# A change to a kernel

A Trainium2 kernel in raw Bass. Each change is traced through the code before it is run; then its result is given, and at the end why.

## The inputs

From the reference program:

~~~python
D_MODEL = 1024
BATCH = 1
SEQ = 1024
DEPTH = 1
DEC_BATCH = 8
DEC_SEQ = 4
PAST_LEN = 8192
PAGE_SIZE = 128
PLE_DIM = 256
GDN_WIDTH = D_MODEL // 2
GDN_HEAD_DIM = 128
GDN_HEADS = GDN_WIDTH // GDN_HEAD_DIM
GDN_QKV_DIM = 3 * GDN_WIDTH
GDN_CONV = 4
GDN_CHUNK = 64
SC_WIDTH = D_MODEL - GDN_WIDTH
SC_CONV = 3
D_FF = 4 * D_MODEL
EPS = 1e-6
OFF_QKV = 0
OFF_A = OFF_QKV + GDN_QKV_DIM
OFF_B = OFF_A + GDN_HEADS
OFF_Z = OFF_B + GDN_HEADS
OFF_SC_B = OFF_Z + GDN_WIDTH
OFF_SC_C = OFF_SC_B + SC_WIDTH
OFF_SC_H = OFF_SC_C + SC_WIDTH
IN_DIM = OFF_SC_H + SC_WIDTH
kernel_name = "hymba_gdn_shortconv_decode_step"
_drawn_inputs = setup_inputs
def setup_inputs(seed: int = 0) -> dict:
    key = jax.random.key(seed)
    ks = jax.random.split(key, 24)
    f32 = jnp.float32
    nrm = lambda k_, shape, scale: jax.random.normal(k_, shape, f32) * scale
    gain = lambda k_, shape: 1.0 + 0.02 * jax.random.normal(k_, shape, f32)
    a_init = jax.random.uniform(ks[10], (DEPTH, GDN_HEADS), f32, 1.0, 16.0)
    dt = jnp.exp(jax.random.uniform(ks[11], (DEPTH, GDN_HEADS), f32, np.log(1e-3), np.log(1e-1)))
    return {
        "x_prompt": nrm(ks[0], (BATCH, SEQ, D_MODEL), 1.0),
        "x_sample": nrm(ks[1], (DEC_BATCH, DEC_SEQ, D_MODEL), 1.0),
        "state_gdn_conv": nrm(ks[2], (DEPTH, DEC_BATCH, GDN_CONV - 1, GDN_QKV_DIM), 1.0),
        "state_gdn": nrm(ks[3], (DEPTH, DEC_BATCH, GDN_HEADS, GDN_HEAD_DIM, GDN_HEAD_DIM), 0.3),
        "state_sc_conv": nrm(ks[4], (DEPTH, DEC_BATCH, SC_CONV - 1, SC_WIDTH), 1.0),
        "p_prompt": nrm(ks[5], (DEPTH, BATCH, SEQ, PLE_DIM), 1.0),
        "p_sample": nrm(ks[6], (DEPTH, DEC_BATCH, DEC_SEQ, PLE_DIM), 1.0),
        "norm_mix": gain(ks[7], (DEPTH, D_MODEL)),
        "w_in": nrm(ks[8], (DEPTH, D_MODEL, IN_DIM), D_MODEL ** -0.5),
        "w_conv_qkv": nrm(ks[9], (DEPTH, GDN_CONV, GDN_QKV_DIM), GDN_CONV ** -0.5),
        "a_log": jnp.log(a_init),
        "dt_bias": dt + jnp.log(-jnp.expm1(-dt)),
        "w_gdn_norm": gain(ks[12], (DEPTH, GDN_HEAD_DIM)),
        "w_conv_sc": nrm(ks[13], (DEPTH, SC_CONV, SC_WIDTH), SC_CONV ** -0.5),
        "w_out": nrm(ks[14], (DEPTH, D_MODEL, D_MODEL), D_MODEL ** -0.5),
        "norm_mlp": gain(ks[15], (DEPTH, D_MODEL)),
        "w_up": nrm(ks[16], (DEPTH, D_MODEL, D_FF), D_MODEL ** -0.5),
        "w_down": nrm(ks[17], (DEPTH, D_FF, D_MODEL), D_FF ** -0.5),
        "norm_ple": gain(ks[18], (DEPTH, D_MODEL)),
        "w_ple_gate": nrm(ks[19], (DEPTH, D_MODEL, D_MODEL), D_MODEL ** -0.5),
        "w_ple_proj": nrm(ks[20], (DEPTH, PLE_DIM, D_MODEL), PLE_DIM ** -0.5),
        "norm_f": gain(ks[21], (D_MODEL,)),
    }
def setup_inputs(seed=0):
    import zlib
    import numpy as np
    out = dict(_drawn_inputs(seed))
    spreads = {}
    factors = {'w_gdn_norm': 8.0, 'norm_mlp': 3.749, 'norm_ple': 8.0, 'norm_f': 2.747}
    for name, (base, spread) in spreads.items():
        noise = np.random.default_rng([zlib.crc32(name.encode()), seed]).standard_normal(out[name].shape)
        drawn = base * np.exp(spread * noise) if base else spread * noise
        out[name] = jnp.asarray(drawn.astype(out[name].dtype))
    for name, factor in factors.items():
        out[name] = (out[name] * factor).astype(out[name].dtype)
    return out
~~~

## The kernel

This version passes the check below. Parts that the changes do not touch are left out, as marked.

~~~python
import concourse.bass as bass
from concourse import mybir
from contextlib import ExitStack
P = 128
D = 1024
KD = D // P
TP = 1024
NB = 8
NT = 4
TS = NB * NT
T = TP + TS
TH = T // 3
# ... lines 13 to 16 left out
NQ = QKV // P
SCW = D - GW
NSC = SCW // P
CW = 4
SW = 3
PAD = CW - 1
SEG = PAD + NT
PRE = PAD + TP + NB * SEG
# ... lines 25 to 41 left out
U_QKV, U_V, U_Z, U_SC, U_OUT = 1, 1 + 2 * H, 1 + NQ, 1 + NQ + NSC, 1 + NQ + 4 * NSC
# ... lines 43 to 81 left out
class Signals:
    def __init__(self, sem):
# ... lines 84 to 101 left out
        self.mm_done = sem("mm_done")
        self.evacuated = sem("evacuated")
# ... lines 104 to 107 left out
        self.chain = sem("chain")
# ... lines 109 to 111 left out
        self.state_put = sem("state_put")
        self.conv_step = sem("conv_step")
        self.silu_made = sem("silu_made")
        self.state_saved = sem("state_saved")
# ... lines 116 to 178 left out
        self.ab_mm = sem("ab_mm")
        self.ab_kept = sem("ab_kept")
# ... lines 181 to 205 left out
        self.r_chain = sem("r_chain")
# ... lines 207 to 212 left out
def trunk(nc, x_p, x_s, st_qkv, st_gdn, st_sc, p_p, p_s, norm_mix, w_in, w_cq, a_log, dt_bias, w_gn, w_cs,
# ... lines 214 to 217 left out
    MUL, ADD, SUB, MAX, MIN = ALU.mult, ALU.add, ALU.subtract, ALU.max, ALU.min
# ... lines 219 to 229 left out
    with ctx:
        def sb(name, shape, dt=f32, scope=ctx):
            return scope.enter_context(nc.sbuf_tensor(name, shape, dt))
        def sem(name):
            return ctx.enter_context(nc.semaphore(name))
        act_hi = sb("act_hi", [P, KD, T], f32r)
        act_lo = sb("act_lo", [P, KD, T], f32r)
# ... lines 237 to 241 left out
        r_b = sb("r_b", [P, T])
# ... lines 243 to 257 left out
        qkv = sb("qkv", [P, NQ, T], scope=mixer)
# ... lines 259 to 265 left out
        pre = [sb(f"pre{i}", [P, PRE], scope=mixer) for i in range(2)]
# ... lines 267 to 280 left out
        st_O = sb("st_O", [P, NQ, PAD * (NB + 1)], scope=mixer)
# ... lines 282 to 298 left out
        st_T = sb("st_T", [P, NQ, PAD * NB], scope=first)
# ... lines 300 to 315 left out
        S = sb("S", [P, H, P], scope=mixer)
# ... lines 317 to 319 left out
        u_hi = [sb(f"u_hi{i}", [P, FC, T], f32r, scope=tail) for i in range(2)]
        u_lo = [sb(f"u_lo{i}", [P, FC, T], f32r, scope=tail) for i in range(2)]
        xres = sb("xres", [P, KD, T], scope=tail)
        ssq = sb("ssq", [P, T], scope=tail)
        tm = [sb(f"tm{i}", [P, TH], scope=tail) for i in range(2)]
        sq = [sb(f"sq{i}", [P, TH], scope=tail) for i in range(2)]
        tail.close()
        late = ExitStack()
        qkv_room = sb("qkv_room", [P, NQ, T], scope=late)
        x_col = [sb(f"x_col{i}", [P, T], scope=late) for i in range(2)]
        late.close()
        ple = ExitStack()
        p_hi = sb("p_hi", [P, KP, T], f32r, scope=ple)
        p_lo = sb("p_lo", [P, KP, T], f32r, scope=ple)
        p_tok = [sb(f"p_tok{t}", [P, PLE], scope=ple) for t in range(NTT + 1)]
        gate = sb("gate", [P, H, T], scope=ple)
        y_tok = [sb(f"y_tok{i}", [P, D], scope=ple) for i in range(3)]
        ple.close()
        pg = [ctx.enter_context(nc.psum_tensor(f"pg{i}", [P, 512], f32)) for i in range(3)]
# ... lines 339 to 347 left out
        sm = Signals(sem)
# ... lines 349 to 352 left out
        def cols(n):
            return slice(n * TH, (n + 1) * TH)
# ... lines 355 to 360 left out
        def samples(ap):
            return ap[:, PAD + TP:PRE].rearrange("p (b s) -> p b s", s=SEG)
        def sample_cv(ap):
            return samples(ap)[:, :, 0:NT]
# ... lines 365 to 379 left out
                MLP_ORDER.append(("up", _c + 1))
            MLP_ORDER.append(("down", _c))
        LAST_TILES = (range(0, 2), range(2, 5), range(5, NTT + 1))
        def last_product(hf, g):
            return (g // 3, g % 3) if hf == 0 else (g % 4, g // 4)
        WIDE = 2 * P
# ... lines 386 to 392 stand in the diff
        A, R = bk[0:3], bk[3:5]
        def chunk(c):
            return slice(c * P, (c + 1) * P)
        def unit_kind(b):
            if b < U_Z:
                return "kqv"[(b - U_QKV) // H], (b - U_QKV) % H
# ... lines 399 to 438 left out
        def sample_heads(a):
            return qkv[:, a * H:(a + 1) * H, TP:T]
        def by_head():
            return pre[1][:, PAD:PAD + TP].rearrange("p (h i m) -> p h i m", h=H, m=TS)
        def placed():
            pitch = pre[1][:, :].ap[0][0]
            return bass.AP(pre[1], PAD, [[pitch, P], [TS * NB, H], [TS + NT, NB], [1, NT]])
        def by_token(ap):
            return ap.rearrange("p (h b t) -> p h b t", h=H, t=NT)
# ... lines 448 to 455 left out
        def _(sp):
# ... lines 457 to 461 left out
            def load_in(b):
                if b < U_OUT:
                    load_w(b, 0, win_v[:, :, offset(b):offset(b) + P], KD)
                else:
                    x = b - U_OUT
                    load_w(b, 0, wout_v[:, :, x * P:(x + 1) * P], KD)
            for t in range(NTT + 1):
                src = x_p[0, t * P:(t + 1) * P, :] if t < NTT else x_s.rearrange("b t d -> (b t) d")
                sp.dma_start(x_tok[t][0:tokens(t), :], src).then_inc(x_loaded[t], 16)
                if t == 0:
                    sp.dma_start(n_mix[:, :], norm_mix[0].rearrange("(k p) -> p k", p=P),
# ... lines 473 to 481 stand in the diff
            load(dtb[:, :], dt_bias.to_broadcast([P, H]))
            for w in range(CW):
                load(cq_w[:, :, w], w_cq[0, w].rearrange("(j p) -> p j", p=P))
            load_in(U_QKV + 1)
            for w in range(SW):
                load(cs_w[:, :, w], w_cs[0, w].rearrange("(j p) -> p j", p=P))
# ... lines 488 to 491 left out
            for b in range(U_QKV + 2, U_F + 2):
                load_in(b)
# ... lines 494 to 496 left out
            def load_xcol(x, j):
                for b in range(4):
                    f = slice(j * P + 32 * b, j * P + 32 * b + 32)
                    dst = x_col[x][32 * b:32 * b + 32, :]
                    sp.dma_start(dst[:, 0:TP].rearrange("i (q j) -> i q j", j=32),
                                 x_p[0, :, f].rearrange("(q i) j -> i q j", i=32)).then_inc(xcol_in[x], 16)
                    sp.dma_start(dst[:, TP:T], x_s.rearrange("b t d -> (b t) d")[:, f]).then_inc(xcol_in[x], 16)
            def load_y(half, part, count):
                sp.wait_ge(sm.y_spilled, 16 * (NSC - 1))
                sp.wait_ge(sm.r_vec, 4 * (count - 1))
                for i in range(NSC - 1):
                    sp.dma_start(qkv[:, 2 * H + i, part], y_dram[i * P:(i + 1) * P, part]).then_inc(yt_loaded[half], 16)
            for k, c, l, a, e in PLAN:
                if k == "begin":
# ... lines 511 to 515 left out
                    load_in(U_F + 2)
                elif k == "y" and c == 1 and l == 4:
                    sp.wait_ge(sm.chain, CHAIN_G)
                    sp.wait_ge(sm.state_put, NQ)
# ... lines 520 to 522 left out
                elif k == "s_kk" or k == "s_xt" or k == "s_y":
# ... lines 524 to 527 left out
                    sp.dma_start(oc_p[0, 0, :, f], flat(buf)[0:PAD, :]).then_inc(sm.states_out, 16)
                    sp.dma_start(oc_s[0, :, :, f].rearrange("b w f -> (b w) f"),
                                 flat(buf)[PAD:PAD * (NB + 1), :]).then_inc(sm.states_out, 16)
                elif k == "vturn" and c == 0:
# ... lines 532 to 541 left out
                    sp.dma_start(qkv[:, H:2 * H, TP:T], z_dram[:, :, TP:T].rearrange("h p t -> p h t")) \
# ... lines 543 to 554 left out
                if k == "kturn":
# ... lines 556 to 558 left out
                    sp.dma_start(qkv[:, H:2 * H, chunk(c)], z_dram[:, :, chunk(c)].rearrange("h p t -> p h t")) \
                        .then_inc(zc_in[c % 2], 16)
                if k == "vturn" and c == NTT - 2:
                    load_y(0, slice(0, TP - 2 * P), NTT - 2)
                if k == "sum" and c == NTT - 1:
                    load_y(1, slice(TP - 2 * P, T), NTT)
# ... lines 565 to 568 left out
                for b, n in thirds(a, e):
                    if n == 2 and b + 3 < U_OUT + 2:
                        load_in(b + 3)
# ... lines 572 to 590 left out
            for hf in range(2):
# ... lines 592 to 596 left out
                if hf == 0:
                    sp.wait_ge(sm.mm_done, 12 * U_PLE)
# ... lines 599 to 609 left out
        def _(pe):
            mm, turn = nc.tensor.matmul, nc.tensor.transpose
            def products(bank, terms):
                for i, (w, a) in enumerate(terms):
                    last = mm(pg[bank][:, 0:TH], w, a, start=i == 0, stop=i == len(terms) - 1)
                return last
            def group(b, p, q, s, bank, terms):
                if 12 * b + q - 2 * s > 0:
                    pe.wait_ge(sm.evacuated, twelfths(b, p, q - 2 * s))
                products(bank, terms).then_inc(sm.mm_done, s)
            def panel_ready(b, p):
                pe.wait_ge(sm.w_lo_made, at(b + 1, p, 2))
            def parts(slot, kt, d, hi, lo, n):
                wh = w_hi[slot][:, :, :].rearrange("p (k d) m -> p k d m", k=kt)
                wl = w_lo[slot][:, :, :].rearrange("p (k d) m -> p k d m", k=kt)
                out = []
                for k in range(kt):
                    out += [(wh[:, k, d, :], hi[:, k, cols(n)]), (wh[:, k, d, :], lo[:, k, cols(n)]),
# ... lines 628 to 638 stand in the diff
                for d in range(per):
                    for n in range(3):
                        if ready is not None and d == 0:
                            pe.wait_ge(*ready(n))
                        if banks_out is not None and d == 0:
                            pe.wait_ge(sm.evacuated, banks_out[n])
                        s = 4 // per
                        group(b, p, (3 * d + n) * s, s, n, parts(b % 2, kt, d, hi, lo, n))
# ... lines 647 to 649 left out
            for t in range(NTT + 1):
# ... lines 651 to 655 left out
                        pe.wait_ge(sm.xw_made, i - 3)
                    for k in range(4):
                        f = slice((4 * hf + k) * P, (4 * hf + k + 1) * P)
                        last = turn(bk[i % 4][:, k * P:k * P + n], x_tok[t][0:n, f], ident[0:n, 0:n])
                    last.then_inc(sm.x_turned, 1)
                if t in (4, 7):
# ... lines 662 to 669 stand in the diff
            for j in range(NSC):
# ... lines 671 to 682 stand in the diff
            mm(bk[1][:, :], ones[:, :], AT[1][:, :, :], start=True, stop=True)
            mm(bk[2][:, 0:TS], ones[0:TS, :], X[0][0:TS, 0, 0:TS], start=True, stop=True).then_inc(sm.r_chain, 1)
            pe.wait_ge(sm.ab_kept, 3)
            for t in range(NTT + 1):
                last = turn(bk[3][0:tokens(t), t * AB:(t + 1) * AB], qkv[0:AB, 0, t * P:t * P + tokens(t)],
                            ident[0:AB, 0:AB])
            last.then_inc(sm.ab_turned, 1)
            first_group(2)
# ... lines 691 to 694 left out
            for b in range(U_QKV + 1, U_F):
                unit(b, 0, KD, act_hi, act_lo, then=row_turn if b == U_F - 2 else None)
                if b == U_F - 3:
                    pe.wait_ge(sm.chain, CHAIN_LOG_A)
                    pe.wait_ge(sm.masks_made, MASKS)
                    pe.wait_ge(sm.r_chain, 9)
# ... lines 701 to 704 left out
            def fill(a, e):
                for i in range(a, e):
# ... lines 707 to 709 left out
                    if r == 0:
                        if n == 0:
                            panel_ready(b, 0)
                        pe.wait_ge(sm.evacuated, 12 * b + 4 * n - 8)
                    k, r = divmod(r, 3)
                    w = (w_hi, w_hi, w_lo)[r][b % 2][:, k, :]
                    last = mm(pg[n][:, 0:TH], w, (act_hi, act_lo, act_hi)[r][:, k, cols(n)],
                              start=k == 0 and r == 0, stop=k == KD - 1 and r == 2)
                    if k == KD - 1 and r == 2:
                        last.then_inc(sm.mm_done, 4)
# ... lines 720 to 723 left out
            def old_state(c):
# ... lines 725 to 729 left out
                per_head(lambda h, v: mm(obank(c)[:, v], S[:, h, :], qkv[:, h, chunk(c)], start=h == 0, stop=False)) \
# ... lines 731 to 739 left out
            for k, c, l, a, e in PLAN:
                x = c % 2
                s = c // 2 % 2
                if k == "kk":
# ... lines 744 to 751 left out
                    per_head(lambda h, v: mm(A[x][:, v], qkv[:, H + h, chunk(c)], qkv[:, H + h, chunk(c)],
                                             start=True, stop=True)).then_inc(sm.kk_mm, 1)
                elif k == "kq":
# ... lines 755 to 757 left out
                    per_head(lambda h, v: mm(A[2][:, v], qkv[:, H + h, chunk(c)], qkv[:, h, chunk(c)],
# ... lines 759 to 803 left out
                elif k == "vturn":
# ... lines 805 to 809 left out
                    per_head(lambda h, v: turn(A[x][:, v], qkv[:, 2 * H + h, chunk(c)], ident[:, :])) \
                        .then_inc(sm.vt_mm, 1)
                elif k == "into" and c > 0:
                    pe.wait_ge(sm.s_updated, 4 * c)
                    per_head(lambda h, v: mm(R[1][:, v], qkv[:, H + h, chunk(c)], S[:, h, :], start=True, stop=True)) \
# ... lines 815 to 923 left out
            def out_unit(x, i):
                b = U_OUT + x
                panel_ready(b, i)
                for n in range(3):
                    group(b, i, 4 * n, 4, n, parts(b % 2, KD, 0, act_hi, act_lo, n))
            panel_ready(U_OUT, 0)
# ... lines 930 to 932 left out
            for n in range(3):
                pe.wait_ge(sm.evacuated, 12 * U_OUT + 4 * n - 8)
                for i, k in enumerate(MIX_ORDER):
                    pe.wait_ge(sm.mix_lo_d, KD * n + i + 1)
                    terms = ((w_hi, act_hi), (w_hi, act_lo), (w_lo, act_hi))
                    for r, (w, m) in enumerate(terms):
                        last = mm(pg[n][:, 0:TH], w[U_OUT % 2][:, k, :], m[:, k, cols(n)],
                                  start=i == r == 0, stop=i == KD - 1 and r == 2)
                last.then_inc(sm.mm_done, 4)
# ... lines 942 to 945 left out
            def sum_squares():
                for n in range(3):
                    last = mm(bk[n][:, 0:TH], ones[:, :], ssq[:, cols(n)], start=True, stop=True)
                last.then_inc(sm.rms_mm, 1)
            def mlp_sums():
                pe.wait_ge(sm.ssq_added, 2 + 3 * KD)
                pe.wait_ge(sm.evacuated, 12 * U_MLP)
# ... lines 953 to 967 left out
            for kind, c in MLP_ORDER:
                u = up_unit(c) if kind == "up" else down_unit(c)
                if kind == "up" and c == 0:
                    for i in range(FC // 2):
                        for x in range(2):
                            unit(u + x, i, KD, act_hi, act_lo, lambda n: (sm.split_lo, KD * (n + 1)),
                                 then=mlp_sums if i == x == 0 else None)
                elif kind == "up":
                    pe.wait_ge(sm.evacuated, 12 * u - 2)
                    with pe.Fori(0, FC // 2) as i:
                        for x in range(2):
                            unit(u + x, i, KD, act_hi, act_lo, lambda n: (sm.split_lo, KD * (n + 1)))
# ... lines 980 to 984 left out
            for hf in range(2):
                u = U_PLE + 5 * hf
                for i in range(2):
                    for x in range(2):
                        unit(u + x, i, KD, act_hi, act_lo, lambda n: (sm.split_lo, 3 * KD + KD * (n + 1)),
# ... lines 990 to 1012 left out
            panel_ready(b, 0)
            for g in range(12):
                d, n = last_product(1, g)
                group(b, 0, g, 1, g % 3, parts(b % 2, KP, d, p_hi, p_lo, n))
# ... lines 1017 to 1021 left out
        def _(act):
            def op(out, in_, func, **kw):
                return nc.scalar.activation(out, in_, func, **kw)
            def split_w(b, p):
                if isinstance(p, int) and b + 2 * p == 2:
                    act.wait_ge(sm.ab_mm, 3)
                elif b >= 2:
                    act.wait_ge(sm.mm_done, twelfths(b - 1, p, 0))
                act.wait_ge(raw_in[b % 2], at(16 * (b // 2 + 1), p, 16))
                act.wait_ge(sm.consts_made, 3)
                op(w_hi[b % 2][:, :, :], w_raw[b % 2][:, :, :], ACT.Copy).then_inc(sm.w_hi_made, 1)
            def unit_done(b, p):
                if b + 2 + (2 * p if isinstance(p, int) else 0) < N_UNITS:
                    split_w(b + 2, p)
# ... lines 1036 to 1042 left out
                    .then_inc(sm.x_squared, 1)
            act.wait_ge(sm.consts_made, 3)
            for t in range(NTT + 1):
                n = tokens(t)
                for hf in range(2):
                    i = 2 * t + hf
# ... lines 1049 to 1056 stand in the diff
                square(t)
            act.wait_ge(sm.x_squared, NTT + 1)
            op(r_tok[:, :], r_tok[:, :], ACT.Sqrt, scale=1.0 / D, bias=eps[:, 0:1]).then_inc(sm.r_chain, 1)
            act.wait_ge(sm.st_turned, 1)
            op(st_T[:, :, :], bk[4][:, 0:288].rearrange("p (j b) -> p j b", j=NQ), ACT.Copy).then_inc(sm.st_ready, 1)
            op(sc_T[:, :, :], bk[4][:, 288:352].rearrange("p (j b) -> p j b", j=NSC), ACT.Copy) \
                .then_inc(sm.st_ready, 1)
            split_w(2, 0)
            act.wait_ge(sm.r_chain, 6)
            op(r_b[:, 0:512], bk[0][:, :], ACT.Copy).then_inc(sm.r_chain, 1)
            op(r_b[:, 512:TP], bk[1][:, :], ACT.Copy).then_inc(sm.r_chain, 1)
            op(r_b[:, TP:T], bk[2][:, 0:TS], ACT.Copy).then_inc(sm.r_chain, 1)
            act.wait_ge(sm.ab_turned, 1)
            op(ab_tokens()[:, 0:NTT, :], bk[3][:, 0:NTT * AB].rearrange("p (t c) -> p t c", t=NTT), ACT.Copy) \
                .then_inc(sm.ab_copied, 1)
            op(ab_tokens()[0:TS, NTT, :], bk[3][0:TS, NTT * AB:NPAR * AB], ACT.Copy).then_inc(sm.ab_copied, 1)
            def silu_unit(b):
                act.wait_ge(sm.conv_step, 4 * b)
                j, y = feature(b), cv[(b - 1) % 2]
                op(qkv[:, j, 0:TP], y[:, 0:TP], ACT.Silu)
                op(qkv[:, j, TP:T].rearrange("p (b t) -> p b t", t=NT), sample_cv(y), ACT.Silu) \
# ... lines 1078 to 1080 left out
            for b in range(U_QKV, U_F):
                unit_done(b, 0)
                if b == U_QKV:
# ... lines 1084 to 1087 left out
                    act.wait_ge(sm.chain, CHAIN_ABS)
                    op(t_b[:, :, :], t_b[:, :, :], ACT.Exp, scale=-1.0).then_inc(sm.ab_exp, 1)
                silu_unit(b)
                if b == U_F - 3:
# ... lines 1092 to 1100 left out
                    act.wait_ge(sm.chain, CHAIN_G)
# ... lines 1102 to 1106 left out
            def before_sum(c):
# ... lines 1108 to 1111 left out
                op(comb[:, :, :], qkv[:, 0:H, chunk(c)], ACT.Square, scale=float(P) * EPS ** 0.5) \
# ... lines 1113 to 1117 left out
            def mixed(i, n):
                k = MIX_ORDER[i]
                if k < H:
# ... lines 1121 to 1123 left out
                    src = qkv[:, k, cols(n)]
                elif k < KD - 1:
# ... lines 1126 to 1128 left out
                    src = qkv[:, H + k, cols(n)]
                else:
                    act.wait_ge(sm.y_made, 3 * (NSC - 1) + n + 1)
                    src = cv[1][:, cols(n)]
                op(act_hi[:, k, cols(n)], src, ACT.Copy).then_inc(sm.mix_hi, 1)
            log_exp()
            for k, c, l, a, e in PLAN:
# ... lines 1136 to 1178 left out
                elif k == "vturn":
                    act.wait_ge(sm.vt_mm, c + 1)
                    act.wait_ge(sm.sk_step, 2 * c + 2)
                    for h in range(H):
                        op(qkv[:, 2 * H + h, chunk(c)], A[x][:, h * P:(h + 1) * P], ACT.Copy, scale=sqk[:, c, h:h + 1]) \
# ... lines 1184 to 1195 left out
                elif k == "sum":
                    act.wait_ge(sm.op_mm, c + 1)
                    op(qkv[:, 0:H, chunk(c)], heads(obank(c)), ACT.Copy).then_inc(sm.o_kept, 1)
# ... lines 1199 to 1208 left out
                elif k == "mix":
                    act.wait_ge(sm.mm_done, 12 * (U_OUT - 1) + 4 * c + 4)
# ... lines 1211 to 1252 left out
                for b, n in thirds(a, e):
# ... lines 1254 to 1259 left out
                    if name == "z" and n == 2:
                        act.wait_ge(sm.evacuated, 12 * b + 12)
                        op(cv[i % 2][:, 0:T], cv[i % 2][:, 0:T], ACT.Silu).then_inc(sm.z_silu, 1)
# ... lines 1263 to 1266 left out
            def rms(scale_count):
# ... lines 1268 to 1271 left out
                for n in range(3):
                    act.wait_ge(sm.rms_log, 3 * scale_count)
                    op(r_b[:, cols(n)], r_b[:, cols(n)], ACT.Exp, scale=-0.5).then_inc(sm.rms_ready, 1)
# ... lines 1275 to 1281 left out
            def out_pair(i):
                last = isinstance(i, int)
                for x in range(2):
# ... lines 1285 to 1287 left out
                    for n in range(3):
# ... lines 1289 to 1291 left out
                        act.wait_ge(sm.evacuated, twelfths(b, i, 4 * n + 4))
# ... lines 1293 to 1295 left out
                        op(sq[g % 2][:, :], x_flat[:, ds(i * 2 * T + x * T + n * TH, TH)], ACT.Square) \
# ... lines 1297 to 1304 left out
            for kind, c in MLP_ORDER:
                u = up_unit(c) if kind == "up" else down_unit(c)
                if kind == "up":
                    with act.Fori(0, FC // 2) as i:
                        for x in range(2):
                            for n in range(3):
                                g = 3 * x + n
                                base = ups + g + 1
                                act.wait_ge(sm.evacuated, twelfths(u + x, i, 4 * n + 4))
# ... lines 1314 to 1316 left out
                                if c >= 2 and n == 0:
                                    act.wait_ge(sm.mm_done, 12 * (down_unit(c - 2) + 4))
                                act.wait_ge(sm.consts_made, 3)
                                op(u_hi[c % 2][:, ds(2 * i + x, 1), cols(n)].rearrange("p a t -> p (a t)"),
# ... lines 1321 to 1327 left out
                else:
                    for i in range(2):
                        for x in range(2):
                            for g in range(6):
                                act.wait_ge(sm.evacuated, twelfths(u + x, i, 2 * g + 2))
                                act.wait_ge(sm.ssq_added, at(3 * KD + 6 * x + g + 1, i, 12))
                                op(sq[g % 2][:, :], xres[:, 4 * i + 2 * x + g // 3, cols(g % 3)], ACT.Square) \
# ... lines 1335 to 1355 left out
            def p_high():
# ... lines 1357 to 1361 left out
                for k in range(KP):
                    op(p_hi[:, k, TP:T], bk[4][:, k * TS:(k + 1) * TS], ACT.Copy).then_inc(sm.p_hi_made, 1)
            for hf in range(2):
                u = U_PLE + 5 * hf
                def gates(i):
                    for x in range(2):
                        for n in range(3):
                            act.wait_ge(sm.evacuated, twelfths(u + x, i, 4 * n + 4))
                            act.wait_ge(sm.consts_made, 3)
                            op(gate[:, ds(2 * i + x, 1), cols(n)].rearrange("p a t -> p (a t)"),
# ... lines 1372 to 1377 left out
                for g in range(12):
# ... lines 1379 to 1382 left out
                    op(sq[g % 2][:, :], xres[:, k, cols(n)], ACT.Square).then_inc(sm.sq_made, 1)
                    act.wait_ge(sm.sq_made, 6 * KD + 12 * hf + g + 1)
                    op(xres[:, k, cols(n)], xres[:, k, cols(n)], ACT.Copy, scale=n_fin[:, k:k + 1]) \
# ... lines 1386 to 1392 left out
        def _(dve):
            tt, ts_, stt = nc.vector.tensor_tensor, nc.vector.tensor_scalar, nc.vector.scalar_tensor_tensor
            def split_w(b, p):
                dve.wait_ge(sm.w_hi_made, at(b + 1, p, 2))
                if isinstance(p, int) and b + 2 * p == 0:
                    tt(w_hi[0][:, :, 2 * H:AB], w_raw[0][:, :, 0:2 * H], w_hi[0][:, :, 0:2 * H].bitcast(f32), SUB) \
                        .then_inc(sm.w_lo_made, 1)
                    return
                tt(w_lo[b % 2][:, :, :], w_raw[b % 2][:, :, :], w_hi[b % 2][:, :, :].bitcast(f32), SUB) \
                    .then_inc(sm.w_lo_made, 1)
            def unit_done(b, p):
                if b + 2 + (2 * p if isinstance(p, int) else 0) < N_UNITS:
                    split_w(b + 2, p)
            def product_ready(b, p, q):
                dve.wait_ge(sm.mm_done, twelfths(b, p, q))
            steps = [0]
            def link(ins):
                steps[0] += 1
                ins.then_inc(sm.chain, 1)
                dve.wait_ge(sm.chain, steps[0])
            def ab_rows(n):
# ... lines 1414 to 1420 stand in the diff
                for hf in range(2):
                    i = 2 * t + hf
                    dve.wait_ge(sm.x_turned, i + 1)
                    if i >= 4:
                        dve.wait_ge(sm.xlo_odd if hf else sm.xlo_even, t - 1)
                    tt(ring[i % 4][:, :, 0:n], heads(bk[i % 4])[:, :, 0:n], spread(n_mix[:, 4 * hf:4 * hf + 4], n), MUL) \
                        .then_inc(sm.xw_made, 1)
# ... lines 1428 to 1435 stand in the diff
            dve.wait_ge(sm.r_chain, 1)
            nc.vector.reciprocal(r_tok[:, :], r_tok[:, :]).then_inc(sm.r_chain, 1)
            dve.wait_ge(sm.r_chain, 2)
            for i in range(2):
                tt(AT[i][:, :, :], ident[:, None, :].to_broadcast([P, 4, P]), spread(r_tok[:, 4 * i:4 * i + 4], P),
                   MUL).then_inc(sm.r_chain, 1)
            ts_(X[0][0:TS, 0, 0:TS], ident[0:TS, 0:TS], r_tok[0:TS, NTT:NPAR], None, MUL).then_inc(sm.r_chain, 1)
            split_w(2, 0)
            def to_columns(buf, n):
                a = n * TH
                e = min(a + TH, TP)
                last = tt(buf[:, PAD + a:PAD + e], pg[n][:, 0:e - a], r_b[:, a:e], MUL)
                if n == 2:
# ... lines 1449 to 1459 stand in the diff
                    dve.wait_ge(sm.evacuated, 12 * b + 12)
                    if b > 2:
                        dve.wait_ge(sm.silu_made, b - 2)
                    ts_(cv[x][:, 0:CV], pre[x][:, 0:CV], cq_w[:, j, 0:1], None, MUL).then_inc(sm.conv_step, 1)
                else:
                    dve.wait_ge(sm.conv_step, 4 * (b - 1) + w)
                    stt(cv[x][:, 0:CV], pre[x][:, w:w + CV], cq_w[:, j, w:w + 1], cv[x][:, 0:CV], MUL, ADD) \
# ... lines 1467 to 1476 left out
            def rates():
                dve.wait_ge(sm.ab_copied, 2)
                dve.wait_ge(sm.buffers_zeroed, ZEROED)
                tt(par[:, 0:NTT, :], ab_tokens()[:, 0:NTT, 0:2 * H], ab_tokens()[:, 0:NTT, 2 * H:AB], ADD) \
                    .then_inc(sm.ab_added, 1)
                tt(par[0:TS, NTT, :], ab_tokens()[0:TS, NTT, 0:2 * H], ab_tokens()[0:TS, NTT, 2 * H:AB], ADD) \
# ... lines 1483 to 1486 left out
                link(tt(t_a[:, :, :], par[:, :, 0:H], dtb[:, None, :].to_broadcast([P, NPAR, H]), ADD))
                link(ts_(t_b[:, :, :], t_a[:, :, :], -1.0, None, MUL))
                link(tt(t_b[:, :, :], t_b[:, :, :], t_a[:, :, :], MAX))
                assert steps[0] == CHAIN_ABS
            def log1p_start():
                dve.wait_ge(sm.ab_exp, 3)
                link(ts_(t_c[:, :, :], t_b[:, :, :], 2.0, None, ADD))
                link(nc.vector.reciprocal(t_c[:, :, :], t_c[:, :, :]))
                link(tt(t_b[:, :, :], t_b[:, :, :], t_c[:, :, :], MUL))
                link(tt(t_c[:, :, :], t_b[:, :, :], t_b[:, :, :], MUL))
                link(ts_(log_a[:, :, :], t_c[:, :, :], 1.0 / 19, None, MUL))
            def log1p_terms(degrees):
                for d in degrees:
                    link(stt(log_a[:, :, :], log_a[:, :, :], 1.0 / d, t_c[:, :, :], ADD, MUL))
            def log1p_end():
                link(stt(log_a[:, :, :], log_a[:, :, :], 1.0, t_b[:, :, :], ADD, MUL))
                link(ts_(t_a[:, :, :], t_a[:, :, :], 0.0, None, MAX))
                link(stt(log_a[:, :, :], log_a[:, :, :], 2.0, t_a[:, :, :], MUL, ADD))
                link(stt(log_a[:, :, :], log_a[:, :, :], -1.0, alog[:, None, :].to_broadcast([P, NPAR, H]), MUL, MUL))
                assert steps[0] == CHAIN_LOG_A
                link(ts_(beta[:, :, :], beta[:, :, :], 1.0, None, ADD))
                link(nc.vector.reciprocal(beta[:, :, :], beta[:, :, :]))
                assert steps[0] == CHAIN_BETA
            def decays():
                dve.wait_ge(sm.g_copied, 2)
                dve.wait_ge(sm.g_exp, 2)
                link(tt(kf[:, :], bk[0][0:TS, 36:40], g_tok[0:TS, NTT, :], SUB))
# ... lines 1514 to 1524 stand in the diff
                convolve(b)
                if b == 1:
                    log1p_start()
                elif b == 2:
                    log1p_terms((17, 15, 13, 11))
# ... lines 1530 to 1548 left out
            def third(b, n):
                name, i = unit_kind(b)
                if b < U_Z:
                    qkv_third(b, n)
# ... lines 1553 to 1557 left out
                product_ready(b, 0, 4 * n + 4)
                if name == "h":
                    if n == 0:
                        dve.wait_ge(sm.sc_put, i + 1)
                    to_columns(pre[1], n).then_inc(sm.evacuated, 4)
                else:
# ... lines 1564 to 1574 left out
                    tt(y[:, cols(n)], pg[n][:, 0:TH], r_b[:, cols(n)], MUL).then_inc(sm.evacuated, 4)
                if n == 2:
                    unit_done(b, 0)
            def short_tap(i, w):
                src = pre[1][:, w + 1:w + 1 + CV]
# ... lines 1580 to 1604 left out
            def scaled(c):
                dve.wait_ge(sm.rs_step, 2 * (c + 1))
                dve.wait_ge(sm.o_kept, c + 1)
                o = qkv[:, 0:H, chunk(c)]
                stt(o, o, gnw[:, 0:1], rs[:, :, :], MUL, MUL).then_inc(sm.o_scaled, 1)
            for k, c, l, a, e in PLAN:
# ... lines 1611 to 1685 left out
                elif k == "into" and c > 0:
                    dve.wait_ge(sm.in_mm, c)
                    dve.wait_ge(sm.vs_made, 4 * (c + 1))
                    for h in range(H):
                        stt(rv[:, h, :], R[1][:, h * P:(h + 1) * P], eneg[:, c, h:h + 1],
                            qkv[:, 2 * H + h, chunk(c)], MUL, ADD).then_inc(sm.r_vec, 1)
# ... lines 1692 to 1708 left out
                elif k == "mix":
                    for i in range(KD):
# ... lines 1711 to 1715 left out
                        tt(act_lo[:, j, cols(c)], src, act_hi[:, j, cols(c)].bitcast(f32), SUB).then_inc(sm.mix_lo_d, 1)
                elif k == "scale":
                    scaled(c)
                if k == "update" and c == 1:
                    dve.wait_ge(sm.zs_loaded, 16)
                    o = qkv[:, 0:H, TP:T]
                    stt(o, o, gnw[:, 0:1], qkv[:, H:2 * H, TP:T], MUL, MUL).then_inc(sm.q_gated, 1)
# ... lines 1723 to 1765 left out
                elif k == "s_put":
# ... lines 1767 to 1769 left out
                    for h in range(H):
                        now = S_in[:, h, 4 * c:4 * c + 4, :]
                        tt(now, now, heads(PUT_BANKS[h]), ADD).then_inc(sm.s_out_made, 1)
# ... lines 1773 to 1780 left out
            def split_x(gain, n, count):
                for k in range(KD):
                    dve.wait_ge(sm.split_hi, count + KD * n + k + 1)
                    stt(act_lo[:, k, cols(n)], xres[:, k, cols(n)], gain[:, k:k + 1],
                        act_hi[:, k, cols(n)].bitcast(f32), MUL, SUB).then_inc(sm.split_lo, 1)
# ... lines 1786 to 1794 left out
            def out_pair(i):
                for x in range(2):
                    b = U_OUT + x
                    for n in range(3):
                        product_ready(b, i, 4 * n + 4)
                        if n == 0:
                            dve.wait_ge(sm.x_blocked, at(x + 1, i, 2))
                        x_t = rows(xres[:, ds(2 * i + x, 1), cols(n)])
                        tt(x_t, x_t, pg[n][:, 0:TH], ADD).then_inc(sm.evacuated, 4)
# ... lines 1804 to 1813 left out
            for kind, c in MLP_ORDER:
                u = up_unit(c) if kind == "up" else down_unit(c)
                if kind == "up":
                    with dve.Fori(0, FC // 2) as i:
                        for x in range(2):
                            for n in range(3):
# ... lines 1820 to 1822 left out
                                product_ready(u + x, i, 4 * n + 4)
                                dve.wait_ge(sm.usq_made, at(ups + g + 1, i, 6))
                                stt(tm[g % 2][:, :], pg[n][:, 0:TH], 0.0, r_b[:, cols(n)], MAX, MUL) \
                                    .then_inc(sm.evacuated, 4)
                                dve.wait_ge(sm.u_hi_made, at(ups + g + 1, i, 6))
                                k = ds(2 * i + x, 1)
                                tt(rows(u_lo[c % 2][:, k, cols(n)]), sq[g % 2][:, :],
                                   rows(u_hi[c % 2][:, k, cols(n)]).bitcast(f32), SUB).then_inc(sm.u_lo_made, 1)
                            unit_done(u + x, i)
                    ups += 3 * FC
                else:
                    def down_pair(i):
                        for x in range(2):
                            for g in range(6):
                                product_ready(u + x, i, 2 * g + 2)
                                x_t = rows(xres[:, ds(4 * i + 2 * x + g // 3, 1), cols(g % 3)])
                                tt(x_t, x_t, pg[g % 3][:, 0:TH], ADD).then_inc(sm.evacuated, 2)
# ... lines 1840 to 1861 left out
            def p_low():
# ... lines 1863 to 1867 left out
                for k in range(KP):
                    dve.wait_ge(sm.p_hi_made, 3 * KP)
                    tt(p_lo[:, k, TP:T], bk[4][:, k * TS:(k + 1) * TS], p_hi[:, k, TP:T].bitcast(f32), SUB) \
                        .then_inc(sm.p_lo_made, 1)
            for hf in range(2):
                u = U_PLE + 5 * hf
                def gates(i):
                    for x in range(2):
                        for n in range(3):
# ... lines 1877 to 1879 left out
                            product_ready(u + x, i, 4 * n + 4)
                            dve.wait_ge(sm.gate_made, at(12 * hf + g + 1, i, 6))
                            tt(tm[g % 2][:, :], pg[n][:, 0:TH], r_b[:, cols(n)], MUL).then_inc(sm.evacuated, 4)
# ... lines 1883 to 1888 left out
                for g in range(12):
                    d, n = last_product(hf, g)
                    product_ready(u + 4, 0, g + 1)
                    tt(tm[g % 2][:, :], pg[g % 3][:, 0:TH], gate[:, d, cols(n)], MUL).then_inc(sm.evacuated, 1)
                    dve.wait_ge(sm.evacuated, twelfths(u + 4, 0, g + 1))
                    x_t = xres[:, 4 * hf + d, cols(n)]
# ... lines 1895 to 1901 left out
        def _(pool):
# ... lines 1903 to 1912 left out
            for i, (s, v) in enumerate(free):
                nc.gpsimd.memset(token[:, i:i + 1], 0.0).then_inc(s, v)
            for t in range(NTT + 1):
# ... lines 1916 to 1918 left out
                tt(act_lo[:, 4:8, t * P:t * P + n], ring[i % 4][:, :, 0:n],
                   act_hi[:, 4:8, t * P:t * P + n].bitcast(f32), SUB).then_inc(sm.xlo_odd, 1)
            for buf in (par[:, :, :], g_tok[:, :, :], pre[0][:, 0:PAD], pre[1][:, 0:PAD]):
                nc.gpsimd.memset(buf, 0.0).then_inc(sm.buffers_zeroed, 1)
            nc.gpsimd.memset(eps_o[:, :], float(P) * EPS * EPS).then_inc(sm.buffers_zeroed, 1)
            def sequences(ap, n):
                return ap.rearrange("p (b w) -> p b w", w=n)
            def put_state(b):
                x, j = (b - 1) % 2, feature(b)
                if b > 2:
                    pool.wait_ge(sm.conv_step, 4 * (b - 2))
                copy(samples(pre[x])[:, :, 0:PAD], sequences(st_T[:, j, :], PAD)).then_inc(sm.state_put, 1)
            def keep_state(b):
                x, j = (b - 1) % 2, feature(b)
                pool.wait_ge(sm.evacuated, 12 * b + 12)
                copy(st_O[:, j, 0:PAD], pre[x][:, TP:TP + PAD]).then_inc(sm.state_saved, 1)
                copy(sequences(st_O[:, j, PAD:PAD * (NB + 1)], PAD), samples(pre[x])[:, :, NT:SEG]) \
                    .then_inc(sm.state_saved, 1)
            pool.wait_ge(sm.buffers_zeroed, ZEROED)
            pool.wait_ge(sm.st_ready, 2)
            for b in (1, 2):
# ... lines 1940 to 1957 left out
            for m, n in ((m_smp, P // NT), (m_blk, NB)):
                v = m[:, :].rearrange("p (n r) -> p n r", r=NT)
                keep(v, 0, [[-NT, n], [0, NT]], 1)
                keep(v, NT - 1, [[NT, n], [0, NT]], -1)
            keep(m_row[:, :], 0, [[-NT, TS]], 1)
            keep(m_row[:, :], NT - 1, [[NT, TS]], -1)
# ... lines 1964 to 1970 left out
            for b in range(U_QKV, U_F):
# ... lines 1972 to 1978 left out
            def decayed(c):
                pool.wait_ge(sm.e_made, c)
                pool.wait_ge(sm.qsq_made, c + 1)
                q = qkv[:, 0:H, chunk(c)]
                tt(q, q, E[:, :, :], MUL).then_inc(sm.qg_made, 1)
            def third(b, n):
# ... lines 1985 to 1989 left out
                if name == "z":
                    if n == 2:
                        pool.wait_ge(sm.z_silu, i + 1)
                        pool.dma_start(z_dram[i], cv[i % 2][:, 0:T]).then_inc(z_spilled[i % 2], 16)
                if name == "c" and n == 0:
                    if i > 0:
                        pool.wait_ge(sm.sc_step, SW * i)
                    copy(samples(pre[1])[:, :, 1:PAD], sequences(sc_T[:, i, :], 2)).then_inc(sm.sc_put, 1)
                if name == "h":
                    pool.wait_ge(sm.evacuated, 12 * b + 4 * n + 4)
                    a = n * TH
                    e = min(a + TH, TP)
                    last = tt(pre[1][:, PAD + a:PAD + e], pre[1][:, PAD + a:PAD + e], cv[1][:, a:e], MUL)
                    if n == 2:
                        now = samples(pre[1])[:, :, PAD:SEG]
                        last.then_inc(sm.h_scaled, 1)
                        last = tt(now, now, cv[1][:, TP:T].rearrange("p (b t) -> p b t", t=NT), MUL)
                    last.then_inc(sm.ch_made, 1)
                    if n == 2:
                        pool.wait_ge(sm.ch_made, 3 * i + 3)
                        pool.wait_ge(sm.h_scaled, i + 1)
                        copy(sc_O[:, i, 0:2], pre[1][:, TP + 1:TP + PAD]).then_inc(sm.state_saved, 1)
                        copy(sequences(sc_O[:, i, 2:2 * (NB + 1)], 2), samples(pre[1])[:, :, NT + 1:SEG]) \
                            .then_inc(sm.state_saved, 1)
                if name == "b":
                    pool.wait_ge(sm.evacuated, 12 * b + 4 * n + 4)
                    pool.wait_ge(sm.sc_step, SW * i + SW)
                    a = n * TH
                    e = min(a + TH, TP)
                    last = tt(cv[1][:, a:e], cv[1][:, a:e], cv[0][:, a:e], MUL)
                    if n == 2:
                        now = cv[1][:, TP:T].rearrange("p (b t) -> p b t", t=NT)
                        last = tt(now, now, sample_cv(cv[0]), MUL)
                    last.then_inc(sm.y_made, 1)
                    if n == 2 and i < NSC - 1:
                        pool.wait_ge(sm.y_made, 3 * i + 3)
                        pool.dma_start(y_dram[i * P:(i + 1) * P, :], cv[1][:, 0:T]).then_inc(sm.y_spilled, 16)
            for k, c, l, a, e in PLAN:
# ... lines 2028 to 2047 left out
                elif k == "s_begin":
                    pool.wait_ge(sm.conv_step, 4 * NQ)
                    pool.wait_ge(sm.state_saved, 2 * NQ)
                    nc.gpsimd.memset(pre[1][:, PAD:PAD + TP], 0.0).then_inc(sm.q_pool, 1)
# ... lines 2052 to 2065 left out
                if k == "scale":
                    pool.wait_ge(sm.o_scaled, c + 1)
                    pool.wait_ge(zc_in[x], 16 * (c // 2 + 1))
                    o = qkv[:, 0:H, chunk(c)]
                    tt(o, o, qkv[:, H:2 * H, chunk(c)], MUL).then_inc(sm.gated, 1)
# ... lines 2071 to 2076 left out
            def add_squares(g, base, i=0, step=0, third=None):
                n = g % 3 if third is None else third
                pool.wait_ge(sm.sq_made, at(base + g + 1, i, step))
                tt(ssq[:, cols(n)], ssq[:, cols(n)], sq[g % 2][:, :], ADD).then_inc(sm.ssq_added, 1)
# ... lines 2081 to 2118 left out
~~~

## The check

Each version is built for the chip and then run in the instruction-level simulator with its race detector on. The run must end, and the outputs must be finite and agree with the reference within bounds. A version can fail by a data race, a semaphore race, a deadlock, NaN or inf, wrong values, a read of memory that it has not written, or a refusal by the build. The simulator fills memory that was never written with NaN and refuses most reads of bytes that still belong to an earlier tile.

## Change 1, to the kernel above

~~~diff
--- before.py
+++ after.py
@@ -386,7 +386,7 @@
         AB = 4 * H
         def ab_tokens():
             return flat(LY[0])[:, 0:NPAR * AB].rearrange("p (t c) -> p t c", t=NPAR)
-        CHAIN_ABS, CHAIN_LOG_A, CHAIN_BETA, CHAIN_G = 3, 20, 22, 24
+        CHAIN_ABS, CHAIN_LOG_A, CHAIN_BETA, CHAIN_G = 5, 22, 24, 26
         PARAMS = 16 * (6 + CW + SW)
         ZEROED = 5
         ring = (XT0[0], XT0[1], PT0[0], PT0[1])
@@ -473,9 +473,10 @@
                                  allow_slow_non_contiguous=True).then_inc(sm.gain_in, 16)
                 if t == 1:
                     load_w(0, 0, win_v[:, :, OFF_A:OFF_A + P], KD)
+                if t == 3:
+                    load_in(U_QKV)
             sp.dma_start(st_in[:, :], st_qkv[0].rearrange("b w f -> (b w) f")).then_inc(sm.states_in, 16)
             sp.dma_start(sc_in[:, :], st_sc[0].rearrange("b w f -> (b w) f")).then_inc(sm.states_in, 16)
-            load_in(U_QKV)
             def load(dst, src):
                 sp.dma_start(dst, src, allow_slow_non_contiguous=True).then_inc(sm.params_in, 16)
             load(alog[:, :], a_log.to_broadcast([P, H]))
@@ -628,11 +629,18 @@
                             (wl[:, k, d, :], hi[:, k, cols(n)])]
                 return out
             def ab_group(n):
+                if n > 0:
+                    pe.wait_ge(sm.ab_kept, n)
                 terms = [(w_hi[0][:, k, :], a[:, k, cols(n)]) for k in range(KD) for a in (act_hi, act_lo)]
-                products(n, terms).then_inc(sm.ab_mm, 1)
-            def first_group(n):
-                pe.wait_ge(sm.ab_kept, n + 1)
-                products(n, parts(1, KD, 0, act_hi, act_lo, n)).then_inc(sm.mm_done, 16 if n == 0 else 4)
+                products(2, terms).then_inc(sm.ab_mm, 1)
+            def first_group(n, a=0, e=3 * KD):
+                if n == 2:
+                    pe.wait_ge(sm.ab_kept, 3)
+                for i, (w, m) in enumerate(parts(1, KD, 0, act_hi, act_lo, n)):
+                    if a <= i < e:
+                        last = mm(pg[n][:, 0:TH], w, m, start=i == 0, stop=i == 3 * KD - 1)
+                if e == 3 * KD:
+                    last.then_inc(sm.mm_done, 16 if n == 0 else 4)
             def unit(b, p, kt, hi, lo, ready=None, banks_out=None, then=None):
                 panel_ready(b, p)
                 per = KD // kt
@@ -662,8 +670,14 @@
                     whole = 3 if t == 4 else 6
                     pe.wait_ge(sm.xlo_even, whole)
                     pe.wait_ge(sm.xlo_odd, whole)
+                if t == 4:
                     panel_ready(0, 0)
-                    ab_group((t - 4) // 3)
+                    ab_group(0)
+                elif t in (5, 6, 7):
+                    panel_ready(U_QKV, 0)
+                    first_group(0, (t - 5) * KD, (t - 4) * KD)
+                if t == 7:
+                    ab_group(1)
             pe.wait_ge(sm.states_in, 32)
             for j in range(NQ):
                 turn(bk[4][:, j * 24:(j + 1) * 24], st_in[:, j * P:(j + 1) * P], ident[0:24, 0:24])
@@ -671,12 +685,10 @@
                 last = turn(bk[4][:, 288 + j * 16:288 + (j + 1) * 16], sc_in[:, j * P:(j + 1) * P],
                             ident[0:16, 0:16])
             last.then_inc(sm.st_turned, 1)
-            panel_ready(U_QKV, 0)
-            first_group(0)
+            first_group(1)
             pe.wait_ge(sm.xlo_even, NTT + 1)
             pe.wait_ge(sm.xlo_odd, NTT + 1)
             ab_group(2)
-            first_group(1)
             pe.wait_ge(sm.r_chain, 5)
             pe.wait_ge(sm.xw_made, 2 * (NTT + 1))
             mm(bk[0][:, :], ones[:, :], AT[0][:, :, :], start=True, stop=True)
@@ -1049,8 +1061,8 @@
                     act.wait_ge(sm.xw_made, i + 1)
                     op(act_hi[:, 4 * hf:4 * hf + 4, t * P:t * P + n], ring[i % 4][:, :, 0:n], ACT.Copy) \
                         .then_inc(sm.xhi_made, 1)
-                if t in (1, 5):
-                    split_w((t - 1) // 4, 0)
+                if t in (1, 3):
+                    split_w((t - 1) // 2, 0)
                 if 2 <= t < 6:
                     square(t - 2)
             for t in range(4, NTT + 1):
@@ -1414,7 +1426,7 @@
                 dve.wait_ge(sm.ab_mm, n + 1)
                 if n == 0:
                     dve.wait_ge(sm.x_squared, 2)
-                nc.vector.tensor_copy(qkv[0:AB, 0, cols(n)], pg[n][0:AB, 0:TH]).then_inc(sm.ab_kept, 1)
+                nc.vector.tensor_copy(qkv[0:AB, 0, cols(n)], pg[2][0:AB, 0:TH]).then_inc(sm.ab_kept, 1)
             dve.wait_ge(sm.gain_in, 16)
             for t in range(NTT + 1):
                 n = tokens(t)
@@ -1428,8 +1440,8 @@
                 dve.wait_ge(sm.xhi_made, 2 * t + 1)
                 tt(act_lo[:, 0:4, t * P:t * P + n], ring[2 * t % 4][:, :, 0:n],
                    act_hi[:, 0:4, t * P:t * P + n].bitcast(f32), SUB).then_inc(sm.xlo_even, 1)
-                if t in (2, 6):
-                    split_w((t - 2) // 4, 0)
+                if t in (2, 4):
+                    split_w((t - 2) // 2, 0)
                 if t in (5, 8):
                     ab_rows((t - 5) // 3)
             ab_rows(2)
@@ -1449,11 +1461,26 @@
                     last = tt(samples(buf)[:, :, PAD:SEG], pg[n][:, e - a:TH].rearrange("p (b t) -> p b t", t=NT),
                               r_b[:, TP:T].rearrange("p (b t) -> p b t", t=NT), MUL)
                 return last
+            def first_third(n):
+                a, e = n * TH, min(n * TH + TH, TP)
+                product_ready(U_QKV, 0, 4 * n + 4)
+                last = nc.vector.tensor_copy(pre[0][:, PAD + a:PAD + e], pg[n][:, 0:e - a])
+                if n == 2:
+                    last = nc.vector.tensor_copy(samples(pre[0])[:, :, PAD:SEG],
+                                                 pg[n][:, e - a:TH].rearrange("p (b t) -> p b t", t=NT))
+                last.then_inc(sm.evacuated, 16 if n == 0 else 4)
+            def first_norm():
+                dve.wait_ge(sm.r_chain, 9)
+                dve.wait_ge(sm.evacuated, 12 * U_QKV + 12)
+                now = pre[0][:, PAD:PAD + TP]
+                link(tt(now, now, r_b[:, 0:TP], MUL))
+                now = samples(pre[0])[:, :, PAD:SEG]
+                link(tt(now, now, r_b[:, TP:T].rearrange("p (b t) -> p b t", t=NT), MUL))
             def qkv_third(b, n):
                 if n == 0:
                     dve.wait_ge(sm.state_put, b)
                 product_ready(b, 0, 4 * n + 4)
-                to_columns(pre[(b - 1) % 2], n).then_inc(sm.evacuated, 16 if b == U_QKV and n == 0 else 4)
+                to_columns(pre[(b - 1) % 2], n).then_inc(sm.evacuated, 4)
             def tap(b, w):
                 x, j = (b - 1) % 2, feature(b)
                 if w == 0:
@@ -1514,11 +1541,15 @@
                 link(tt(ktl[:, :, :], bk[0][:, 40:72].rearrange("p (t h) -> p t h", h=H), g_tok[:, 0:NTT, :], SUB))
                 assert steps[0] == CHAIN_G
                 ts_(eneg[:, :, :], eneg[:, :, :], -1.0, None, MUL).then_inc(sm.gl_made, 1)
-            dve.wait_ge(sm.r_chain, 9)
+            dve.wait_ge(sm.state_put, U_QKV)
+            for n in range(3):
+                first_third(n)
+            first_norm()
             dve.wait_ge(sm.params_in, PARAMS)
             for b in range(U_QKV, U_F):
-                for n in range(3):
-                    qkv_third(b, n)
+                if b > U_QKV:
+                    for n in range(3):
+                        qkv_third(b, n)
                 unit_done(b, 0)
                 if b == 1:
                     rates()
~~~

### Trace

1. The diff, hunk by hunk:
 - CHAIN_ABS, CHAIN_LOG_A, CHAIN_BETA and CHAIN_G each rise by 2.
 - SP: `load_in(U_QKV)` moves from after the x loads to t == 3 (raw_in[1], w_raw[1]).
 - PE: `ab_group` always writes pg[2] and waits `ab_kept, n`. `first_group` takes a slice a..e of its 24 products; only the last slice increments `mm_done`.
 - PE x loop: `ab_group(0)` at t 4; thirds of `first_group(0)` at t 5, 6 and 7; `ab_group(1)` at t 7. After the loop: `first_group(1)`, then `ab_group(2)`.
 - ACT: `split_w(1)` at t 3. DVE: `split_w(1)` at t 4. `ab_rows` reads pg[2].
 - DVE: new `first_third` (raw copy pg[n] to pre[0], increments `evacuated`) and `first_norm` (in-place multiply of pre[0] by r_b, two links). `qkv_third` always increments by 4.
 - DVE main: `state_put` wait, three `first_third`, `first_norm`, then the loop skips `qkv_third` for b = 1.

2. Chain count. `first_norm` issues two links before `rates()`, which issues three more: steps = 5 at `assert steps[0] == CHAIN_ABS`. `log1p_start` to `log1p_end` formerly reached 20 at the assert on CHAIN_LOG_A and now reach 22; then 24 and 26. Printed waiters use the constants, so the renumbering agrees.

3. Does the split panel arrive without a cycle? SP issues the U_QKV load at t 3. ACT at t 3 runs `split_w(1,0)`; b + 2p = 1, so only raw_in[1] >= 16 and `consts_made` gate it. DVE at t 4 waits `w_hi_made` 2. PE at t 5 waits `w_lo_made` 2. DVE at t 4 needs `x_turned` 10, which PE issues at t 4 before `ab_group(0)`. PE's turns for t = 5 precede its wait. No cycle.

4. Are the moved operands complete? `ab_group(0)` and `first_group(0)` read columns 0..351, tiles 0 to 2; PE waits for 3 on `xlo_even` and `xlo_odd` at t 4. `ab_group(1)` and `first_group(1)` read 352..703, tiles 2 to 5; the t 7 wait is 6. `ab_group(2)` and `first_group(2)` follow the wait for NTT+1 = 9. Complete in each case.

5. pg[2] reuse. `ab_group(0)` fills it and sets `ab_mm` 1; DVE's `ab_rows(0)` at t 5 sets `ab_kept` 1; PE `ab_group(1)` at t 7 waits for 1. `ab_rows(1)` at t 8 gives 2, which `ab_group(2)` waits for. `ab_rows(2)` gives 3, which both the turns and `first_group(2)` wait for. Each engine issues the step the other needs first, so this handoff neither collides nor cycles.

6. Accumulation in pg[0] across t 5, 6 and 7. Slices are 0..7, 8..15 and 16..23. start is on i = 0 only, stop on i = 23. Turns go to bk[0..3] and `ab_group(1)` goes to pg[2]. The Trainium skill's PSUM page says a first matmul clears bits only in its own bank and quadrants, so the open group in pg[0] keeps its partial sum if bk names other banks. Three pg tensors and bk[0..4] make eight banks, and the old code used pg[n] beside live bk data. `mm_done` reads 16, 20, 24 after the three groups.

7. `first_third` waits. It waits `mm_done` 16, 20, 24 and sets `evacuated` to 16, 20, 24. Unit 2's group for n = 0 needs 24 + 0 - 8 = 16; for n = 2 it needs 24. PSUM is freed correctly. Widths: n = 2 has a = 704, e = 1024, so 320 prompt columns and 32 sample columns, viewed as 8 by 4. VectorE may read PSUM and write SBUF.

8. Can DVE hang on `state_put` 1? Pool's `put_state(1)` needs `st_ready` 2, from ACT after `st_turned`, which PE sends before `first_group(1)`. ACT's preceding Sqrt needs only `x_squared`. The AT products were formed by DVE before this point, so PE passes `r_chain` 5 and reaches `first_group(2)`. No cycle.

9. Convolution input on DVE. `first_norm` waits `r_chain` 9 and `evacuated` 24, so the raw copies have landed; each multiply is linked, and `link` waits for its completion. The first tap reads pre[0] only after that. On DVE the in-place change is ordered.

10. Who else reads pre[0] on the strength of `evacuated`? Formerly `evacuated` 24 meant that pre[0] held values already multiplied by r_b. Now it means raw values. Pool's `keep_state(1)`, unchanged:
 `pool.wait_ge(sm.evacuated, 12 * b + 12)`, i.e. 24, then
 `copy(st_O[:, j, 0:PAD], pre[x][:, TP:TP + PAD])` with x = 0, and
 `copy(..., samples(pre[x])[:, :, NT:SEG])`.
 The first reads columns 1024..1026. `first_norm`'s first multiply writes PAD..PAD+TP-1 = 3..1026, so all three columns are being rewritten. The second reads sample slots 4..6 of each segment; `first_norm`'s second multiply writes slots 3..6.

11. Does anything order those Pool reads after `first_norm`? The third `first_third` raises `evacuated` to 24; `first_norm` comes later and signals only `chain`. `keep_state` has no wait on `chain`. Pool's `put_state(1)` and `(2)` have no `conv_step` wait, since b > 2 fails. `put_state(3)` waits `conv_step` 4, but that protects its own overwrite of pre[0], and it would have to follow `keep_state(1)` to leave the old contents readable. Pool's mask work and lines 1964 to 1978 are partly left out; no printed line there waits on `chain`, and the old meaning of `evacuated` needed none. On the other side, `first_norm` waits only `r_chain` and `evacuated`, neither signalled by `keep_state`. So read and write are unordered both ways.

12. Consequence. If Pool is early, st_O takes unnormalised state and the conv-state outputs are wrong; if late, the values can be right. In both cases the pair has no ordering edge. For b >= 2, `to_columns` still multiplies before `evacuated` rises, so only unit 1 is affected.

13. Weighing. Staging, banks, counts and chain close. The fault is Pool's copy out of pre[0] against DVE's in-place normalisation. A missing edge exists on every schedule, while wrong values depend on timing, so the race detector is expected to report first. The forecast is a data race on pre[0], tempered slightly by the unprinted Pool lines.

Verdict before the run: it fails with a data race (chance of passing: 6 in 100).

### Result

The version failed with a data race.

~~~text
RaceCondition: Single-core race (core 0)
READ(pre0) without proper synchronization with prior op WRITE(pre0) which is DVE instruction #42, but this READ is only synchronized with DVE instructions through #41.
Prior Instruction I-11408 : DVE TensorTensor wait:S[evacuated]>=24 out=[dt.float32@pre0_set+3:[[1083, 128], [1, 1024]]] in=[dt.float32@pre0_set+3:[[1083, 128], [1, 1024]], dt.float32@r_b_set:[[1056, 128], [1, 1024]]] op=AluOpType.mult  update:S[chain]++1
Current Instruction I-15147 :  PL TensorCopy wait:S[evacuated]>=24 out=[dt.float32@st_O_set+108:[[324, 128], [1, 3]]] in=[dt.float32@pre0_set+1024:[[1083, 128], [1, 3]]]  update:S[state_saved]++1
~~~

## Trying a fix

Steps 10 and 11 found this: I-11408, DVE instruction #42, is `first_norm`'s prompt multiply over columns 3 to 1026, and I-15147 is `keep_state(1)` on Pool reading columns 1024 to 1026. `evacuated` 24 covers only the raw copies, so Pool needs `chain` 2 as well.

~~~diff
--- before.py
+++ after.py
@@ -1963,4 +1963,6 @@
                 x, j = (b - 1) % 2, feature(b)
                 pool.wait_ge(sm.evacuated, 12 * b + 12)
+                if b == U_QKV:
+                    pool.wait_ge(sm.chain, 2)
                 copy(st_O[:, j, 0:PAD], pre[x][:, TP:TP + PAD]).then_inc(sm.state_saved, 1)
                 copy(sequences(st_O[:, j, PAD:PAD * (NB + 1)], PAD), samples(pre[x])[:, :, NT:SEG]) \
~~~

`chain` 2 follows both multiplies, so both copies of unit 1 read finished values. Later `link` increments follow the counted ones, which keeps the wait free of a semaphore race. `first_norm` waits on nothing that `keep_state(1)` signals, so no cycle is seen. Later units still normalise before `evacuated` rises. The remaining risk is a second fault in the early groups, or a use of `chain` in unprinted lines. Chance of passing: 88 in 100.

The patched version passed the check.

The patched version passed in the simulator; it was not run on a chip. The patch cures the fault: one Pool wait orders both copies of unit 1 after both multiplies. It gives up only the overlap of those copies with `first_norm`, which was never valid, and keeps the staging, the early raw copies and the early release of the banks. The risks that the forecast left open did not show.

## Why change 1 failed

The deciding rule is that a wait covers only what precedes the increments it counts. It rests on the code and the message; the Trainium skill's architecture page adds that engines run in parallel, ordered only by semaphores, and calls unsynced access to the same memory a real hazard. Before the change, `to_columns` multiplied by `r_b` before `evacuated` rose, so that wait covered finished values. A chip could save unnormalised state; not run.

The trace in hindsight. The forecast before the run was right. Steps 10 and 11 decided it, naming the pair and the missing `chain` wait.

One reason in step 11 is false: `put_state(3)` "would have to follow `keep_state(1)` to leave the old contents readable". It writes sample slots 0 to 2, while `keep_state` reads slots 4 to 6 and columns 1024 to 1026, which are disjoint. The cells that `keep_state` reads are rewritten by `qkv_third(3)`, after `state_put` 3.

Step 6 rested on the left-out definition of `bk`. Step 11 left unprinted Pool lines open; the message settles that none of them orders this read after DVE #42. The pass of the patched version supports the counts and handoffs of steps 2 to 9.

To carry over. When an evacuation is split into a raw copy and a later in-place scaling, check every reader on another engine that waits on the copy's semaphore, because that count no longer covers the final write.
